# First full raw-Bass version of the short-conv / pooling / squared-ReLU trunk: streamed weights, float32r hi/lo products, hand-placed semaphores

A Trainium2 kernel in raw Bass, reviewed for correctness before it was run.

## The reference

~~~python
import jax, jax.numpy as jnp
from jax import lax
import numpy as np
D_MODEL = 2048
BATCH = 1
SEQ = 256
DEPTH = 1
D_MIX = D_MODEL
D_CONV = D_MIX // 2
CONV_HEADS = 16
D_POOL = D_MIX - D_CONV
POOL_WINDOWS = (2, 4, 8, 16)
N_POOL_GROUPS = len(POOL_WINDOWS)
POOL_GROUP_DIM = D_POOL // N_POOL_GROUPS
CONV_WIDTH = 3
D_IN_PROJ = 3 * D_CONV + D_POOL
D_FF = 4 * D_MODEL
EPS = 1e-6
kernel_name = "hybrid_shortconv_pool_sqrelu_trunk"
def _rmsnorm(x, g):
    xf = x.astype(jnp.float32)
    r = lax.rsqrt(jnp.mean(xf * xf, axis=-1, keepdims=True) + EPS)
    return (xf * r).astype(x.dtype) * g
def _short_conv_mixer(b, c, xt, conv_w):
    u = c * xt
    s = u.shape[1]
    u_pad = jnp.pad(u, ((0, 0), (CONV_WIDTH - 1, 0), (0, 0)))
    conv = conv_w[0] * u_pad[:, 0:s] + conv_w[1] * u_pad[:, 1:s + 1] + conv_w[2] * u_pad[:, 2:s + 2]
    return b * conv
def _pool_mixer(v, pool_w, pool_scale):
    bsz, s, _ = v.shape
    vg = v.reshape(bsz, s, N_POOL_GROUPS, POOL_GROUP_DIM)
    csum = jnp.cumsum(vg.astype(jnp.float32), axis=1)
    pos = jnp.arange(s, dtype=jnp.float32)
    outs = []
    for g, w in enumerate(POOL_WINDOWS):
        cs = csum[:, :, g]
        lagged = jnp.pad(cs[:, :s - w], ((0, 0), (w, 0), (0, 0)))
        count = jnp.minimum(pos + 1.0, float(w))[None, :, None]
        mean = (cs - lagged) / count
        outs.append(mean.astype(v.dtype) - vg[:, :, g])
    d = jnp.stack(outs, axis=2)
    y = jnp.einsum('bsgc,gcd->bsgd', d, pool_w).reshape(bsz, s, D_POOL)
    return y * pool_scale
def setup_inputs(seed: int = 0) -> dict:
    key = jax.random.key(seed)
    ks = jax.random.split(key, 12)
    f32 = jnp.float32
    x = jax.random.normal(ks[0], (BATCH, SEQ, D_MODEL), f32)
    w_in = jax.random.normal(ks[1], (DEPTH, D_MODEL, D_IN_PROJ), f32) * D_MODEL ** -0.5
    conv_w = jax.random.normal(ks[2], (DEPTH, CONV_WIDTH, D_CONV), f32) * CONV_WIDTH ** -0.5
    pool_w = jax.random.normal(ks[3], (DEPTH, N_POOL_GROUPS, POOL_GROUP_DIM, POOL_GROUP_DIM), f32) * POOL_GROUP_DIM ** -0.5
    pool_scale = 1.0 + 0.1 * jax.random.normal(ks[4], (DEPTH, D_POOL), f32)
    w_out = jax.random.normal(ks[5], (DEPTH, D_MIX, D_MODEL), f32) * D_MIX ** -0.5
    norm_mix = 1.0 + 0.05 * jax.random.normal(ks[6], (DEPTH, D_MODEL), f32)
    norm_mlp = 1.0 + 0.05 * jax.random.normal(ks[7], (DEPTH, D_MODEL), f32)
    w_up = jax.random.normal(ks[8], (DEPTH, D_MODEL, D_FF), f32) * D_MODEL ** -0.5
    w_down = jax.random.normal(ks[9], (DEPTH, D_FF, D_MODEL), f32) * D_FF ** -0.5
    norm_final = 1.0 + 0.05 * jax.random.normal(ks[10], (D_MODEL,), f32)
    return {"x": x, "w_in": w_in, "conv_w": conv_w, "pool_w": pool_w, "pool_scale": pool_scale,
            "w_out": w_out, "norm_mix": norm_mix, "norm_mlp": norm_mlp, "w_up": w_up,
            "w_down": w_down, "norm_final": norm_final}
def reference(x, w_in, conv_w, pool_w, pool_scale, w_out, norm_mix, norm_mlp, w_up, w_down, norm_final):
    for l in range(DEPTH):
        h = _rmsnorm(x, norm_mix[l])
        proj = jnp.einsum('bsd,de->bse', h, w_in[l])
        b = proj[..., 0:D_CONV]
        c = proj[..., D_CONV:2 * D_CONV]
        xt = proj[..., 2 * D_CONV:3 * D_CONV]
        v = proj[..., 3 * D_CONV:]
        y_conv = _short_conv_mixer(b, c, xt, conv_w[l])
        y_pool = _pool_mixer(v, pool_w[l], pool_scale[l])
        y = jnp.concatenate([y_conv, y_pool], axis=-1)
        x = x + jnp.einsum('bse,ed->bsd', y, w_out[l])
        h = _rmsnorm(x, norm_mlp[l])
        u = jax.nn.relu(jnp.einsum('bsd,df->bsf', h, w_up[l]))
        x = x + jnp.einsum('bsf,fd->bsd', u * u, w_down[l])
    return _rmsnorm(x, norm_final)
_drawn_inputs = setup_inputs
def setup_inputs(seed=0):
    import zlib
    import numpy as np
    out = dict(_drawn_inputs(seed))
    spreads = {}
    factors = {}
    for name, (base, spread) in spreads.items():
        noise = np.random.default_rng([zlib.crc32(name.encode()), seed]).standard_normal(out[name].shape)
        drawn = base * np.exp(spread * noise) if base else spread * noise
        out[name] = __import__('jax').numpy.asarray(drawn.astype(out[name].dtype))
    for name, factor in factors.items():
        out[name] = (out[name] * factor).astype(out[name].dtype)
    return out
~~~

## The kernel

A first version; none has passed the check yet.

The kernel computes the whole layer on one core with features on partitions and tokens on the free axis. The weights `w_in`, `w_out`, `w_up` and `w_down` stream through a four-chunk buffer in 44 blocks of 512 output columns. Each weight and activation is split into a float32r high part and a remainder, so that one 512-wide matmul plus one 256-wide correction gives near-fp32 products. RMS scales are applied per token after the products, and pooling, convolution and residual work are fitted between blocks while PSUM alternates between two sets of four banks.

~~~python
import concourse.bass as bass
from concourse import mybir
from contextlib import ExitStack
import numpy as np
D = 2048
S = 256
P = 128
D_CONV = D_POOL = D // 2
WINDOWS = (2, 4, 8, 16)
GROUP = D_POOL // len(WINDOWS)
D_FF = 4 * D
EPS = 1e-6
KT = D // P
NT = 4
BLOCK_COLS = NT * P
CHUNKS = 4
CK = KT // CHUNKS
CHUNK_W = CK * BLOCK_COLS
IN_BLOCKS = (3 * D_CONV + D_POOL) // BLOCK_COLS
OUT_BLOCKS = D // BLOCK_COLS
PARTS = D_FF // D
PART_BLOCKS = 2 * OUT_BLOCKS
FIRST_OUT = IN_BLOCKS
FIRST_UP = FIRST_OUT + OUT_BLOCKS
BLOCKS = FIRST_UP + PARTS * PART_BLOCKS
POOL_JOBS = 2
POOL_AFTER = 4
PAD = max(WINDOWS) // 2
EDGE = max(WINDOWS)
G_MIX, G_MLP, G_FINAL = 0, KT, 2 * KT
CONV_W = 3 * KT
POOL_SCALE = CONV_W + 3 * (KT // 2)
EDGE_INV = POOL_SCALE + KT // 2
PARAMS = EDGE_INV + len(WINDOWS) * EDGE
def turn(n):
    return n if isinstance(n, int) and n < POOL_AFTER else n + POOL_JOBS
def build(nc, x_t, w_stream, pool_w, params, out):
    F32, F32R = mybir.dt.float32, mybir.dt.float32r
    ALU, ACT = mybir.AluOpType, mybir.ActivationFunctionType
    ctx = ExitStack()
    with ctx:
        def sb(name, shape, dt=F32):
            return ctx.enter_context(nc.sbuf_tensor(name, shape, dt))
        def sem(name):
            return ctx.enter_context(nc.semaphore(name))
        w_raw = sb("w_raw", [P, CHUNKS, CHUNK_W])
        w_hi = sb("w_hi", [P, CHUNKS, CHUNK_W], F32R)
        w_lo = sb("w_lo", [P, CHUNKS, CHUNK_W], F32R)
        x = sb("x", [P, KT, S])
        act_a = sb("act_a", [P, KT, 2 * S], F32R)
        act_b = sb("act_b", [P, KT, 2 * S], F32R)
        v_mem = sb("v_mem", [P, (KT // 2) * (PAD + S)])
        c_mem = sb("c_mem", [P, (KT // 2) * (2 + S)])
        win = sb("win", [P, 2, 2, PAD + S])
        cross = sb("cross", [P, NT, S])
        val = sb("val", [P, NT, S])
        inv_rms = sb("inv_rms", [P, S])
        mean_of = sb("mean_of", [P, P])
        prm = sb("prm", [P, PARAMS])
        ps = ctx.enter_context(nc.psum_tensor("ps", [P, 2 * NT, 2 * S], F32))
        v = v_mem[:, :].rearrange("p (k s) -> p k s", k=KT // 2)
        conv = v
        squares = v_mem[:, 0:2 * NT * S].rearrange("p (k s) -> p k s", k=2 * NT)
        u = c_mem[:, :].rearrange("p (k s) -> p k s", k=KT // 2)
        pool_raw = c_mem[:, 0:CHUNK_W]
        pool_hi = act_b[:, 8:12, :]
        pool_lo = act_b[:, 12:16, :]
        params_loaded = sem("params_loaded")
        pool_w_loaded = sem("pool_w_loaded")
        x_loaded = [sem(f"x_loaded{c}") for c in range(CHUNKS)]
        piece_loaded = [sem(f"piece_loaded{k}") for k in range(CK - 1)]
        raw_loaded = [sem(f"raw_loaded{c}") for c in range(CHUNKS)]
        piece_hi = sem("piece_hi")
        piece_lo = sem("piece_lo")
        hi_ready = sem("hi_ready")
        lo_ready = sem("lo_ready")
        chunk_used = sem("chunk_used")
        cross_ready = sem("cross_ready")
        summed = sem("summed")
        x_hi_ready = sem("x_hi_ready")
        x_lo_ready = sem("x_lo_ready")
        act_hi_ready = sem("act_hi_ready")
        act_ready = sem("act_ready")
        value_ready = sem("value_ready")
        squares_ready = sem("squares_ready")
        squares_added = sem("squares_added")
        mean_ready = sem("mean_ready")
        rms_ready = sem("rms_ready")
        inv_rms_ready = sem("inv_rms_ready")
        x_updated = sem("x_updated")
        x_scaled = sem("x_scaled")
        normed = sem("normed")
        gated = sem("gated")
        taps = sem("taps")
        window_step = sem("window_step")
        diff_ready = sem("diff_ready")
        diff_hi = sem("diff_hi")
        diff_act = sem("diff_act")
        pool_hi_ready = sem("pool_hi_ready")
        pool_w_ready = sem("pool_w_ready")
        pool_done = sem("pool_done")
        consts_set = sem("consts_set")
        v_pads_zero = sem("v_pads_zero")
        u_pads_zero = sem("u_pads_zero")
        out_ready = sem("out_ready")
        out_stored = sem("out_stored")
        def bank_halves(parity, half):
            return ps[:, NT * parity:NT * parity + NT, half * S:(half + 1) * S]
        def hi(a, k0, k1):
            return a[:, k0:k1, 0:S]
        def lo(a, k0, k1):
            return a[:, k0:k1, S:2 * S]
        def col(c):
            return prm[:, c:c + 1]
        block = ctx.enter_context(nc.Block())
        @block.sync
        def _(sp):
            def load_x(c):
                sp.dma_start(x[:, CK * c:CK * c + CK, :], x_t[:, CK * c:CK * c + CK, :])\
                  .then_inc(x_loaded[c], 16)
            load_x(0)
            for k in range(CK):
                piece = slice(BLOCK_COLS * k, BLOCK_COLS * (k + 1))
                sp.dma_start(w_raw[:, 0, piece], w_stream[0, :, piece])\
                  .then_inc(piece_loaded[k] if k < CK - 1 else raw_loaded[0], 16)
            for c in range(1, CHUNKS):
                load_x(c)
                sp.dma_start(w_raw[:, c, :], w_stream[c, :, :]).then_inc(raw_loaded[c], 16)
            with sp.Fori(1, BLOCKS) as n:
                for c in range(CHUNKS):
                    sp.wait_ge(lo_ready, 4 * n + (c - 3))
                    sp.dma_start(w_raw[:, c, :], w_stream[bass.ds(4 * n + c, 1), :, :]
                                 .rearrange("a p w -> (a p) w")).then_inc(raw_loaded[c], 16)
            for j in range(NT):
                sp.wait_ge(out_ready, j + 1)
                sp.dma_start(out[:, NT * j:NT * j + NT, :], x[:, NT * j:NT * j + NT, :])\
                  .then_inc(out_stored, 16)
            sp.wait_ge(out_stored, 16 * NT)
        @block.gpsimd
        def _(pool):
            pool.memset(mean_of[:, :], 1.0 / D).then_inc(consts_set, 1)
            pool.memset(win[:, :, :, 0:PAD], 0.0).then_inc(consts_set, 1)
            pool.wait_ge(pool_w_ready, 1)
            pool.memset(u[:, :, 0:2], 0.0).then_inc(u_pads_zero, 1)
            pool.wait_ge(inv_rms_ready, 1)
            pool.memset(v[:, :, 0:PAD], 0.0).then_inc(v_pads_zero, 1)
        @block.tensor
        def _(pe):
            def pair(bank, weights_hi, weights_lo, act, first, last):
                if last:
                    pe.matmul(ps[:, bank, 0:S], weights_lo, act[:, 0:S], start=False, stop=False)
                mm = pe.matmul(ps[:, bank, :], weights_hi, act, start=first, stop=last)
                if not last:
                    mm = pe.matmul(ps[:, bank, 0:S], weights_lo, act[:, 0:S], start=False, stop=False)
                return mm
            def products(src, c, k, t, nts=range(NT)):
                kt = CK * c + k
                for nt in nts:
                    at = BLOCK_COLS * k + P * nt
                    mm = pair(NT * (t % 2) + nt, w_hi[:, c, at:at + P], w_lo[:, c, at:at + P],
                              src[:, kt, :], kt == 0, kt == KT - 1)
                return mm
            def gemm_block(n, src, half, acts_before=None, mean_in_last_bank=0):
                if not (isinstance(n, int) and n < 2):
                    pe.wait_ge(summed, turn(n) - 1)
                for c in range(CHUNKS):
                    if acts_before is not None:
                        pe.wait_ge(act_ready, acts_before + (c + 1))
                    pe.wait_ge(lo_ready, 4 * n + (c + 1))
                    for k in range(CK):
                        if mean_in_last_bank and c == 0 and k == 0:
                            products(src, c, k, half, range(NT - 1))
                            pe.wait_ge(rms_ready, mean_in_last_bank)
                            products(src, c, k, half, range(NT - 1, NT))
                        else:
                            mm = products(src, c, k, half)
                    mm.then_inc(chunk_used, 1)
            def mean_square(r, bank):
                pe.wait_ge(squares_added, 3 * (r + 1))
                for q in range(NT):
                    mm = pe.matmul(ps[:, bank, 0:S], mean_of[:, :], squares[:, q, :],
                                   start=(q == 0), stop=(q == NT - 1))
                mm.then_inc(mean_ready, 1)
            def pool_job(j):
                pe.wait_ge(diff_act, 2 * j + 2)
                pe.wait_ge(summed, POOL_AFTER + j - 1)
                for g in (2 * j, 2 * j + 1):
                    for dt in range(2):
                        bank = NT * (j % 2) + 2 * (g % 2) + dt
                        for kc in range(2):
                            at = S * kc + P * dt
                            mm = pair(bank, pool_hi[:, g, at:at + P], pool_lo[:, g, at:at + P],
                                      act_b[:, 2 * g + kc, :], kc == 0, kc == 1)
                mm.then_inc(pool_done, 1)
            for c in range(CHUNKS):
                if c > 0:
                    pe.wait_ge(lo_ready, c + 1)
                for k in range(CK):
                    if c == 0:
                        if k < CK - 1:
                            pe.wait_ge(piece_lo, k + 1)
                        else:
                            pe.wait_ge(lo_ready, 1)
                    pe.wait_ge(x_lo_ready, CK * c + k + 1)
                    mm = products(act_a, c, k, 0)
                mm.then_inc(chunk_used, 1)
            pe.wait_ge(consts_set, 2)
            mean_square(0, 2 * NT - 1)
            gemm_block(1, act_a, 1, mean_in_last_bank=1)
            gemm_block(2, act_a, 0)
            gemm_block(3, act_a, 1)
            pe.wait_ge(pool_w_ready, 1)
            for j in range(POOL_JOBS):
                pool_job(j)
            with pe.Fori(0, 2) as i:
                gemm_block(2 * i + POOL_AFTER, act_a, 0)
                gemm_block(2 * i + (POOL_AFTER + 1), act_a, 1)
            with pe.Fori(0, 2) as i:
                gemm_block(2 * i + FIRST_OUT, act_b, 0, 0)
                gemm_block(2 * i + (FIRST_OUT + 1), act_b, 1, 0)
            gemm_block(FIRST_UP, act_a, 0, 4)
            mean_square(1, 2 * NT - 1)
            gemm_block(FIRST_UP + 1, act_a, 1, mean_in_last_bank=2)
            gemm_block(FIRST_UP + 2, act_a, 0)
            gemm_block(FIRST_UP + 3, act_a, 1)
            with pe.Fori(0, 2) as i:
                gemm_block(2 * i + (FIRST_UP + 4), act_b, 0, 8)
                gemm_block(2 * i + (FIRST_UP + 5), act_b, 1, 8)
            with pe.Fori(1, PARTS) as p:
                with pe.Fori(0, 2) as i:
                    n = 2 * i + PART_BLOCKS * p + FIRST_UP
                    gemm_block(n, act_a, 0)
                    gemm_block(n + 1, act_a, 1)
                with pe.Fori(0, 2) as i:
                    n = 2 * i + PART_BLOCKS * p + (FIRST_UP + 4)
                    gemm_block(n, act_b, 0, 4 * p + 8)
                    gemm_block(n + 1, act_b, 1, 4 * p + 8)
            mean_square(2, 0)
        @block.scalar
        def _(act):
            act.dma_start(prm[:, :], params[:, :]).then_inc(params_loaded, 16)
            act.dma_start(pool_raw, pool_w[:, :]).then_inc(pool_w_loaded, 16)
            def split(n, c):
                act.wait_ge(raw_loaded[c], 16 * n + 16)
                if not (isinstance(n, int) and n == 0):
                    act.wait_ge(chunk_used, 4 * n + (c - 3))
                act.activation(w_hi[:, c, :], w_raw[:, c, :], ACT.Copy).then_inc(hi_ready, 1)
            def take_cross(t, parity):
                if not (isinstance(t, int) and t == 0):
                    act.wait_ge(summed, t)
                act.activation(cross[:, :, :], bank_halves(parity, 1), ACT.Copy).then_inc(cross_ready, 1)
            def take_block(n, parity):
                act.wait_ge(chunk_used, 4 * n + 4)
                take_cross(turn(n), parity)
            def section(n, before_last=None, parity=1):
                for c in range(CHUNKS - 1):
                    split(n, c)
                if before_last:
                    take_block(n - 1, parity)
                    before_last()
                split(n, CHUNKS - 1)
            def nothing():
                pass
            def act_b_hi(values, k0):
                def go():
                    act.wait_ge(value_ready, values)
                    act.activation(hi(act_b, k0, k0 + NT), val[:, :, :], ACT.Copy)\
                       .then_inc(act_hi_ready, 1)
                return go
            def square(r, q):
                if q >= 2:
                    act.wait_ge(squares_added, 3 * r + q - 1)
                at = 0 if q == 0 else NT
                act.activation(squares[:, at:at + NT, :], x[:, NT * q:NT * q + NT, :], ACT.Square)\
                   .then_inc(squares_ready, 1)
            def root(r, bank):
                act.wait_ge(mean_ready, r + 1)
                act.activation(inv_rms[:, :], ps[:, bank, 0:S], ACT.Sqrt, bias=EPS, scale=1.0)\
                   .then_inc(rms_ready, 1)
            def x_tiles(c):
                act.wait_ge(x_loaded[c], 16)
                for k in range(CK * c, CK * c + CK):
                    act.activation(act_a[:, k, 0:S], x[:, k, :], ACT.Copy, scale=col(G_MIX + k))\
                       .then_inc(x_hi_ready, 1)
            act.wait_ge(params_loaded, 16)
            act.wait_ge(x_loaded[0], 16)
            for k in range(CK):
                act.activation(act_a[:, k, 0:S], x[:, k, :], ACT.Copy, scale=col(G_MIX + k))\
                   .then_inc(x_hi_ready, 1)
                piece = slice(BLOCK_COLS * k, BLOCK_COLS * (k + 1))
                act.wait_ge(piece_loaded[k] if k < CK - 1 else raw_loaded[0], 16)
                act.activation(w_hi[:, 0, piece], w_raw[:, 0, piece], ACT.Copy)\
                   .then_inc(piece_hi if k < CK - 1 else hi_ready, 1)
            for c in range(1, CHUNKS):
                x_tiles(c)
                split(0, c)
            act.wait_ge(pool_w_loaded, 16)
            act.activation(pool_hi, pool_raw.rearrange("p (g w) -> p g w", g=4), ACT.Copy)\
               .then_inc(pool_hi_ready, 1)
            for q in range(4):
                square(0, q)
            def diffs(j):
                for g in (2 * j, 2 * j + 1):
                    act.wait_ge(diff_ready, g + 1)
                    act.activation(hi(act_b, 2 * g, 2 * g + 2), val_diff(g), ACT.Copy)\
                       .then_inc(diff_hi, 1)
            def val_diff(g):
                return win[:, g % 2, :, PAD:PAD + S]
            for c in range(CHUNKS - 1):
                split(1, c)
            root(0, 2 * NT - 1)
            take_block(0, 0)
            split(1, CHUNKS - 1)
            diffs(0)
            section(2, nothing, 1)
            diffs(1)
            section(3, nothing, 0)
            for c in range(CHUNKS - 1):
                split(4, c)
            take_block(3, 1)
            for j in range(POOL_JOBS):
                act.wait_ge(pool_done, j + 1)
                take_cross(POOL_AFTER + j, j)
                act.wait_ge(summed, POOL_AFTER + j + 1)
                for i in range(NT):
                    mm = act.activation(act_b[:, NT * j + i, 0:S], val[:, i, :], ACT.Copy,
                                        scale=col(POOL_SCALE + NT * j + i))
                mm.then_inc(act_hi_ready, 1)
                if j == 0:
                    split(4, CHUNKS - 1)
            section(5, nothing, 0)
            section(6, nothing, 1)
            section(7, act_b_hi(1, 8), 0)
            section(8, act_b_hi(2, 12), 1)
            def new_x(j):
                def go():
                    act.wait_ge(x_updated, j + 1)
                    for i in range(NT * j, NT * j + NT):
                        a = act.activation(act_a[:, i, 0:S], x[:, i, :], ACT.Copy,
                                           scale=col(G_MLP + i))
                    a.then_inc(act_hi_ready, 1)
                    square(1, j)
                return go
            for j in range(OUT_BLOCKS):
                section(FIRST_OUT + 1 + j, new_x(j), j % 2)
            def up_down(n, p):
                for j in range(3):
                    section(n + (1 + j), act_b_hi(4 * p + (3 + j), NT * j), j % 2)
                section(n + 4, act_b_hi(4 * p + 6, NT * 3), 1)
                for j in range(3):
                    section(n + (5 + j), nothing, j % 2)
            n = FIRST_UP
            for c in range(CHUNKS - 1):
                split(n + 1, c)
            root(1, 2 * NT - 1)
            take_block(n, 0)
            act_b_hi(3, 0)()
            split(n + 1, CHUNKS - 1)
            for j in range(1, 4):
                section(n + (1 + j), act_b_hi(3 + j, NT * j), j % 2)
            for j in range(3):
                section(n + (5 + j), nothing, j % 2)
            with act.Fori(1, PARTS) as p:
                n = PART_BLOCKS * p + FIRST_UP
                section(n, nothing, 1)
                up_down(n, p)
            for q in range(4):
                if q == 3:
                    take_block(BLOCKS - 1, 1)
                act.wait_ge(x_updated, 4 * PARTS + q + 1)
                square(2, q)
                for i in range(NT * q, NT * q + NT):
                    if i == NT * q:
                        act.wait_ge(squares_ready, 8 + q + 1)
                    a = act.activation(x[:, i, :], x[:, i, :], ACT.Copy, scale=col(G_FINAL + i))
                a.then_inc(x_scaled, 1)
            root(2, 0)
        @block.vector
        def _(dve):
            def split(n, c):
                dve.wait_ge(hi_ready, 4 * n + (c + 1))
                dve.tensor_tensor(out=w_lo[:, c, :], in0=w_raw[:, c, :],
                                  in1=w_hi[:, c, :].bitcast(F32), op=ALU.subtract)\
                   .then_inc(lo_ready, 1)
            def add_halves(t, parity):
                dve.wait_ge(cross_ready, t + 1)
                dve.tensor_tensor(out=val[:, :, :], in0=bank_halves(parity, 0),
                                  in1=cross[:, :, :], op=ALU.add).then_inc(summed, 1)
                dve.wait_ge(summed, t + 1)
            def section(n, before_last=None, parity=1):
                for c in range(CHUNKS - 1):
                    split(n, c)
                if before_last:
                    add_halves(turn(n - 1), parity)
                    before_last()
                split(n, CHUNKS - 1)
            def by_token():
                return inv_rms[:, None, :].to_broadcast([P, NT, S])
            def times_inv_rms(count, to):
                dve.tensor_tensor(out=to, in0=val[:, :, :], in1=by_token(), op=ALU.mult)\
                   .then_inc(normed, 1)
                dve.wait_ge(normed, count)
            def lo_of_val(count, k0):
                dve.wait_ge(act_hi_ready, count)
                dve.tensor_tensor(out=lo(act_b, k0, k0 + NT), in0=val[:, :, :],
                                  in1=hi(act_b, k0, k0 + NT).bitcast(F32), op=ALU.subtract)\
                   .then_inc(act_ready, 1)
            def lo_of_scaled(to, src, c):
                return dve.scalar_tensor_tensor(out=to[:, S:2 * S], in0=src, scalar=col(c),
                                                in1=to[:, 0:S].bitcast(F32),
                                                op0=ALU.mult, op1=ALU.subtract)
            def add_squares(r, q):
                dve.wait_ge(squares_ready, 4 * r + q + 1)
                if q >= 2:
                    dve.wait_ge(squares_added, 3 * r + q - 1)
                if q:
                    dve.tensor_tensor(out=squares[:, 0:NT, :], in0=squares[:, 0:NT, :],
                                      in1=squares[:, NT:2 * NT, :], op=ALU.add)\
                       .then_inc(squares_added, 1)
            def invert(r):
                dve.wait_ge(rms_ready, r + 1)
                dve.reciprocal(inv_rms[:, :], inv_rms[:, :]).then_inc(inv_rms_ready, 1)
                dve.wait_ge(inv_rms_ready, r + 1)
            def x_tile(k):
                dve.wait_ge(x_hi_ready, k + 1)
                lo_of_scaled(act_a[:, k, :], x[:, k, :], G_MIX + k).then_inc(x_lo_ready, 1)
            for k in range(CK):
                x_tile(k)
                piece = slice(BLOCK_COLS * k, BLOCK_COLS * (k + 1))
                if k < CK - 1:
                    dve.wait_ge(piece_hi, k + 1)
                else:
                    dve.wait_ge(hi_ready, 1)
                dve.tensor_tensor(out=w_lo[:, 0, piece], in0=w_raw[:, 0, piece],
                                  in1=w_hi[:, 0, piece].bitcast(F32), op=ALU.subtract)\
                   .then_inc(piece_lo if k < CK - 1 else lo_ready, 1)
            for c in range(1, CHUNKS):
                for k in range(CK * c, CK * c + CK):
                    x_tile(k)
                split(0, c)
            dve.wait_ge(pool_hi_ready, 1)
            dve.tensor_tensor(out=pool_lo, in0=pool_raw.rearrange("p (g w) -> p g w", g=4),
                              in1=pool_hi.bitcast(F32), op=ALU.subtract).then_inc(pool_w_ready, 1)
            for q in range(4):
                add_squares(0, q)
            steps = [0]
            def window(op):
                op.then_inc(window_step, 1)
                steps[0] += 1
                dve.wait_ge(window_step, steps[0])
            def diff(g):
                vg = v[:, 2 * g:2 * g + 2, :]
                src, to = vg, 0
                n_steps = g + 1
                to = (g + 1 + n_steps - 1) % 2
                for i in range(n_steps):
                    shift = 1 << i
                    dst = win[:, to, :, :]
                    window(dve.tensor_tensor(out=dst[:, :, PAD:PAD + S], in0=src[:, :, PAD:PAD + S],
                                             in1=src[:, :, PAD - shift:PAD + S - shift], op=ALU.add))
                    src, to = dst, 1 - to
                d = win[:, g % 2, :, :]
                edge_inv = prm[:, EDGE_INV + EDGE * g:EDGE_INV + EDGE * (g + 1)]
                edge_inv = edge_inv[:, None, :].to_broadcast([P, 2, EDGE])
                window(dve.tensor_tensor(out=d[:, :, PAD:PAD + EDGE], in0=src[:, :, PAD:PAD + EDGE],
                                         in1=edge_inv, op=ALU.mult))
                window(dve.tensor_tensor(out=d[:, :, PAD:PAD + EDGE], in0=d[:, :, PAD:PAD + EDGE],
                                         in1=vg[:, :, PAD:PAD + EDGE], op=ALU.subtract))
                dve.scalar_tensor_tensor(out=d[:, :, PAD + EDGE:PAD + S],
                                         in0=src[:, :, PAD + EDGE:PAD + S],
                                         scalar=1.0 / WINDOWS[g], in1=vg[:, :, PAD + EDGE:PAD + S],
                                         op0=ALU.mult, op1=ALU.subtract).then_inc(diff_ready, 1)
                dve.wait_ge(diff_hi, g + 1)
                dve.tensor_tensor(out=lo(act_b, 2 * g, 2 * g + 2), in0=d[:, :, PAD:PAD + S],
                                  in1=hi(act_b, 2 * g, 2 * g + 2).bitcast(F32), op=ALU.subtract)\
                   .then_inc(diff_act, 1)
            def v_block(j):
                def go():
                    if j == 0:
                        dve.wait_ge(v_pads_zero, 1)
                        dve.wait_ge(consts_set, 2)
                    times_inv_rms(j + 1, v[:, NT * j:NT * j + NT, PAD:PAD + S])
                return go
            for c in range(CHUNKS - 1):
                split(1, c)
            invert(0)
            add_halves(0, 0)
            v_block(0)()
            split(1, CHUNKS - 1)
            diff(0)
            diff(1)
            section(2, v_block(1), 1)
            diff(2)
            diff(3)
            def c_block(j):
                def go():
                    if j == 0:
                        dve.wait_ge(u_pads_zero, 1)
                    times_inv_rms(3 + j, u[:, NT * j:NT * j + NT, 2:2 + S])
                return go
            def xt_block(j):
                def go():
                    times_inv_rms(5 + j, val[:, :, :])
                    uj = u[:, NT * j:NT * j + NT, :]
                    dve.tensor_tensor(out=uj[:, :, 2:2 + S], in0=uj[:, :, 2:2 + S],
                                      in1=val[:, :, :], op=ALU.mult).then_inc(gated, 1)
                    dve.wait_ge(gated, j + 1)
                    for tap in range(3):
                        for i in range(NT * j, NT * j + NT):
                            w = col(CONV_W + (KT // 2) * tap + i)
                            to = conv[:, i, PAD:PAD + S]
                            if tap == 0:
                                op = dve.tensor_scalar(to, u[:, i, 0:S], w, None, op0=ALU.mult)
                            else:
                                op = dve.scalar_tensor_tensor(out=to, in0=u[:, i, tap:tap + S],
                                                              scalar=w, in1=to,
                                                              op0=ALU.mult, op1=ALU.add)
                        op.then_inc(taps, 1)
                        dve.wait_ge(taps, 3 * j + tap + 1)
                return go
            def b_block(j):
                def go():
                    times_inv_rms(7 + j, val[:, :, :])
                    dve.tensor_tensor(out=val[:, :, :], in0=val[:, :, :],
                                      in1=conv[:, NT * j:NT * j + NT, PAD:PAD + S], op=ALU.mult)\
                       .then_inc(value_ready, 1)
                    dve.wait_ge(value_ready, j + 1)
                    lo_of_val(3 + j, 8 + NT * j)
                return go
            section(3, c_block(0), 0)
            for c in range(CHUNKS - 1):
                split(4, c)
            add_halves(turn(3), 1)
            c_block(1)()
            for j in range(POOL_JOBS):
                add_halves(POOL_AFTER + j, j)
                dve.wait_ge(act_hi_ready, j + 1)
                for i in range(NT):
                    op = lo_of_scaled(act_b[:, NT * j + i, :], val[:, i, :],
                                      POOL_SCALE + NT * j + i)
                op.then_inc(act_ready, 1)
                if j == 0:
                    split(4, CHUNKS - 1)
            section(5, xt_block(0), 0)
            section(6, xt_block(1), 1)
            section(7, b_block(0), 0)
            section(8, b_block(1), 1)
            def add_to_x(count, j):
                xj = x[:, NT * j:NT * j + NT, :]
                dve.tensor_tensor(out=xj, in0=xj, in1=val[:, :, :], op=ALU.add)\
                   .then_inc(x_updated, 1)
            def new_x(j):
                def go():
                    add_to_x(j + 1, j)
                    dve.wait_ge(x_updated, j + 1)
                    dve.wait_ge(act_hi_ready, 4 + j + 1)
                    for i in range(NT * j, NT * j + NT):
                        op = lo_of_scaled(act_a[:, i, :], x[:, i, :], G_MLP + i)
                    op.then_inc(act_ready, 1)
                    add_squares(1, j)
                return go
            for j in range(OUT_BLOCKS):
                section(FIRST_OUT + 1 + j, new_x(j), j % 2)
            def up(p, j):
                def go():
                    times_inv_rms(4 * p + (9 + j), val[:, :, :])
                    dve.scalar_tensor_tensor(out=val[:, :, :], in0=val[:, :, :], scalar=0.0,
                                             in1=val[:, :, :], op0=ALU.max, op1=ALU.mult)\
                       .then_inc(value_ready, 1)
                    dve.wait_ge(value_ready, 4 * p + (3 + j))
                    lo_of_val(4 * p + (9 + j), NT * j)
                return go
            def down(p, j):
                def go():
                    add_to_x(None, j)
                return go
            n = FIRST_UP
            for c in range(CHUNKS - 1):
                split(n + 1, c)
            invert(1)
            add_halves(turn(n), 0)
            up(0, 0)()
            split(n + 1, CHUNKS - 1)
            for j in range(1, 4):
                section(n + (1 + j), up(0, j), j % 2)
            for j in range(3):
                section(n + (5 + j), down(0, j), j % 2)
            with dve.Fori(1, PARTS) as p:
                n = PART_BLOCKS * p + FIRST_UP
                section(n, down(p - 1, 3), 1)
                for j in range(4):
                    section(n + (1 + j), up(p, j), j % 2)
                for j in range(3):
                    section(n + (5 + j), down(p, j), j % 2)
            for q in range(4):
                if q == 3:
                    add_halves(turn(BLOCKS - 1), 1)
                    add_to_x(None, 3)
                add_squares(2, q)
            invert(2)
            for q in range(4):
                dve.wait_ge(x_scaled, q + 1)
                xq = x[:, NT * q:NT * q + NT, :]
                dve.tensor_tensor(out=xq, in0=xq, in1=by_token(), op=ALU.mult)\
                   .then_inc(out_ready, 1)
def blocks_of(w, order):
    w = w.reshape(CHUNKS, CK, P, -1, BLOCK_COLS)[:, :, :, order]
    return w.transpose(3, 0, 2, 1, 4).reshape(len(order) * CHUNKS, P, CHUNK_W)
def kernel(x, w_in, conv_w, pool_w, pool_scale, w_out, norm_mix, norm_mlp, w_up, w_down, norm_final):
    import concourse.bacc as bacc
    from concourse.bass_utils import run_bass_kernel_spmd
    x, w_in, conv_w, pool_w, pool_scale, w_out, norm_mix, norm_mlp, w_up, w_down, norm_final = (
        np.asarray(a) for a in (x, w_in, conv_w, pool_w, pool_scale, w_out, norm_mix, norm_mlp,
                                w_up, w_down, norm_final))
    def tiles(a):
        return a.reshape(-1, P).T
    stream = [blocks_of(w_in[0], [6, 7, 2, 3, 4, 5, 0, 1])]
    stream.append(blocks_of(np.concatenate([w_out[0][D_CONV:], w_out[0][:D_CONV]]), [0, 1, 2, 3]))
    for p in range(PARTS):
        stream.append(blocks_of(w_up[0][:, D * p:D * (p + 1)], [0, 1, 2, 3]))
        stream.append(blocks_of(w_down[0][D * p:D * (p + 1)], [0, 1, 2, 3]))
    edge_inv = np.array([[1.0 / min(t + 1, w) for t in range(EDGE)] for w in WINDOWS], np.float32)
    arrays = {
        "x_t": np.ascontiguousarray(x[0].T.reshape(KT, P, S).transpose(1, 0, 2)),
        "w_stream": np.concatenate(stream),
        "pool_w": np.ascontiguousarray(
            pool_w[0].reshape(len(WINDOWS), 2, P, GROUP).transpose(2, 0, 1, 3).reshape(P, CHUNK_W)),
        "params": np.ascontiguousarray(np.concatenate(
            [tiles(norm_mix[0]), tiles(norm_mlp[0]), tiles(norm_final),
             tiles(conv_w[0][0]), tiles(conv_w[0][1]), tiles(conv_w[0][2]), tiles(pool_scale[0]),
             np.broadcast_to(edge_inv.reshape(1, -1), (P, edge_inv.size))], axis=1)),
    }
    nc = bacc.Bacc("TRN2", target_bir_lowering=False, num_devices=1)
    F32 = mybir.dt.float32
    ins = [nc.dram_tensor(name, a.shape, F32, kind="ExternalInput").ap() for name, a in arrays.items()]
    out = nc.dram_tensor("out", (P, KT, S), F32, kind="ExternalOutput").ap()
    build(nc, *ins, out)
    r = run_bass_kernel_spmd(nc, [arrays], core_ids=[0])
    got = r.results[0]["out"]
    return np.ascontiguousarray(got.transpose(1, 0, 2).reshape(D, S).T).reshape(1, S, D)
~~~

## The check

The check is the build for the chip, then a run in the instruction-level simulator with its race detector on. The run must end, and the outputs must be finite and agree with the reference within bounds. The ways it can end:

A. it passes
B. a data race: two accesses to the same memory (SBUF, PSUM or DRAM) that nothing orders, a PSUM bank conflict among them
C. a semaphore race: a wait that different increments can meet, or an increment or clear that is not ordered with a wait and can change what the wait sees
D. deadlock or hang: instructions wait on each other for ever, whether the build finds the cycle, the simulator stops, or the run times out
E. NaN or inf turns up in an output or on the way
F. wrong values: finite, but they differ from the reference by more than the check allows
G. a read of memory that was never written or still holds another tile's data, or an access out of bounds
H. the build refuses the kernel: no space, an operand or instruction that the hardware rules do not allow, or a check of the builder such as low-precision accumulation
I. the chip stops the program with an error

## The review, before the run

**Weight stream.** SP refills `w_raw[:, c, :]` after `lo_ready >= 4n+c-3`, which is the DVE split of chunk (n-1, c). That split follows the ACT read through `hi_ready`. ACT overwrites `w_hi` after `chunk_used >= 4n+c-3`, which is PE's last matmul on (n-1, c). The DVE write of `w_lo` follows that through `hi_ready`. Each `raw_loaded[c]` has one DMA in flight, and the pieces of chunk 0 have their own semaphores. Safe.

**PSUM.** Turns are blocks 0–3 as 0–3, pool jobs as 4 and 5, and block n≥4 as n+2, so turn parity equals bank parity throughout. PE waits `summed >= turn(n)-1`, meaning the turn two back has been summed. The pool jobs wait for 3 and 4, and block 4 waits for 5. ACT rewrites `cross` after `summed >= t`. The total is 46 turns, and the last is `turn(43)` = 45.

**Borrowed banks.**
- Mean 0 uses bank 7 before block 1, and `rms_ready` holds back only nt=3.
- Mean 1 uses bank 7 after block 11. `squares_added >= 6` comes from `add_squares(1, 3)`, which DVE issues after `add_halves(13, 1)`.
- Mean 2 uses bank 0 after turn 44 has been summed.

All three are ordered. Each accumulation opens with a whole-bank `start`; on the last k, `pair` issues the correction first, so `stop` covers all 512 columns.

**Counts.**
- `act_hi_ready` and `act_ready`: 2 for pool, 2 for conv, 4 for new x, then 4 per part. The waits at 0, 4, 8 and 4p+8 plus c+1 match.
- `normed` reaches 8 before the MLP, and `up` starts at 9.
- `value_ready` is 2+4p+j+1, which matches `4 * p + (3 + j)`.
- `x_updated` is 4+16=20, and the tail waits for 17..20.
- `squares_added` is 3 per norm.

**Aliases.**
- `squares` / `v` / `conv`: v is written after `rms_ready`, so after PE has read the squares. The second use of the squares follows `value_ready >= 2`, the last conv read.
- `pool_raw` / `u`: the pads are cleared after `pool_w_ready`.
- `pool_hi` and `pool_lo` in act_b[8:16] are overwritten only after ACT has waited for `pool_done` 2.
- `act_a` is rewritten after block 8, so after every in-projection read. `act_b` is rewritten by `up` only after the previous down blocks.

**val and inv_rms.** ACT's reads of val end before the DVE subtraction, which waits on `act_hi_ready`. ACT rewrites inv_rms only after seeing a `value_ready` that follows its last use.

**Same-engine reads on DVE.** Dependent steps wait on their own semaphores, `summed`, `normed`, `gated`, `taps`, `window_step` and `value_ready` among them. Groups of four operations that signal only on the last rely on in-order completion.

**Pooling.** `to` always starts at 1, so the final sum lands in win[(g+1)%2] and `d` is win[g%2], the other buffer. The largest shift is 8=PAD, and both sets of pads are zeroed. The first 16 tokens use the exact counts.

**Deadlock.** ACT and DVE walk the same section order. ACT `root(0)` needs squares that are finished before `split(1, …)`. `act_ready` 4 needs block 7 only. In the tail, ACT's q=3 cross precedes the `x_updated` 20 that it then waits for. No cycle found.

**Layouts and numerics.** `blocks_of` gives row 128(4c+k)+p. The order [6,7,2,3,4,5,0,1] is v, c, xt, b, and w_out has its pool rows first to match act_b. Deferring the RMS scale is exact, since the projection is linear. The MLP applies it before `max`/`mult`.

**Space and rules.** SBUF totals 211,456 bytes per partition. The Trainium skill's SBUF page gives about 208 KiB usable, so it fits with about 1.3 KiB spare. PSUM is exactly full. GpSimd touches no PSUM, and `add_halves` has one PSUM input.

**Least trusted.** The build side: `bias=EPS` given as a float to `Sqrt`, register-valued waits in nested `Fori`, and the thin SBUF margin. The skill's ScalarE page allows an immediate bias. Next comes the bank 7 loan, which depends on DVE program order rather than a direct wait.

Chances: A 0.68, B 0.07, C 0.02, D 0.04, E 0.01, F 0.04, G 0.02, H 0.11, I 0.01.

Forecast: A

## The result

The version failed with a data race.

~~~text
RaceCondition: Single-core race (core 0)
WRITE(val) without proper synchronization with prior op READ(val) which is DVE instruction #79, but this WRITE is only synchronized with DVE instructions through #78.
Prior Instruction I-3701 : DVE TensorScalarPtr wait:S[act_hi_ready]>=1 out=[dt.float32r@act_b_set+256:[[8192, 128], [1, 256]]] in=[dt.float32@val_set:[[1024, 128], [1, 256]], dt.float32@prm_set+72:[[144, 128], [1, 1]], dt.float32@act_b_set:[[8192, 128], [1, 256]]] op0=AluOpType.mult reverse0=False op1=AluOpType.subtract reverse1=False apply_transpose=False is_tensor_scalar_addr=False is_scalar_tensor_tensor=True is_tensor_tensor_scan=False negate_second_output=False 
Current Instruction I-3708 : DVE TensorTensor wait:S[cross_ready]>=6 out=[dt.float32@val_set:[[1024, 128], [1, 1024]]] in=[dt.float32@ps_set+2048:[[4096, 128], [512, 4], [1, 256]], dt.float32@cross_set:[[1024, 128], [1, 1024]]] op=AluOpType.add  update:S[summed]++1
~~~

## The repair

A later version passed the same check. Against the failing version:

~~~diff
--- before.py
+++ after.py
@@ -405,6 +405,7 @@
                 dve.tensor_tensor(out=lo(act_b, k0, k0 + NT), in0=val[:, :, :],
                                   in1=hi(act_b, k0, k0 + NT).bitcast(F32), op=ALU.subtract)\
                    .then_inc(act_ready, 1)
+                dve.wait_ge(act_ready, count)
             def lo_of_scaled(to, src, c):
                 return dve.scalar_tensor_tensor(out=to[:, S:2 * S], in0=src, scalar=col(c),
                                                 in1=to[:, 0:S].bitcast(F32),
@@ -474,6 +475,7 @@
                 dve.tensor_tensor(out=lo(act_b, 2 * g, 2 * g + 2), in0=d[:, :, PAD:PAD + S],
                                   in1=hi(act_b, 2 * g, 2 * g + 2).bitcast(F32), op=ALU.subtract)\
                    .then_inc(diff_act, 1)
+                dve.wait_ge(diff_act, g + 1)
             def v_block(j):
                 def go():
                     if j == 0:
@@ -539,6 +541,7 @@
                     op = lo_of_scaled(act_b[:, NT * j + i, :], val[:, i, :],
                                       POOL_SCALE + NT * j + i)
                 op.then_inc(act_ready, 1)
+                dve.wait_ge(act_ready, j + 1)
                 if j == 0:
                     split(4, CHUNKS - 1)
             section(5, xt_block(0), 0)
@@ -549,10 +552,10 @@
                 xj = x[:, NT * j:NT * j + NT, :]
                 dve.tensor_tensor(out=xj, in0=xj, in1=val[:, :, :], op=ALU.add)\
                    .then_inc(x_updated, 1)
+                dve.wait_ge(x_updated, count)
             def new_x(j):
                 def go():
                     add_to_x(j + 1, j)
-                    dve.wait_ge(x_updated, j + 1)
                     dve.wait_ge(act_hi_ready, 4 + j + 1)
                     for i in range(NT * j, NT * j + NT):
                         op = lo_of_scaled(act_a[:, i, :], x[:, i, :], G_MLP + i)
@@ -572,7 +575,7 @@
                 return go
             def down(p, j):
                 def go():
-                    add_to_x(None, j)
+                    add_to_x(4 * p + (5 + j), j)
                 return go
             n = FIRST_UP
             for c in range(CHUNKS - 1):
@@ -595,7 +598,7 @@
             for q in range(4):
                 if q == 3:
                     add_halves(turn(BLOCKS - 1), 1)
-                    add_to_x(None, 3)
+                    add_to_x(4 * PARTS + 4, 3)
                 add_squares(2, q)
             invert(2)
             for q in range(4):
~~~

## Which parts matter

Each of these was run through the same check:

- only the part of the repair at lines 408 to 408 (from `def lo_of_scaled(to, src, c):`) of the failing version: failed with a data race, as before
- only the part of the repair at lines 477 to 477 (from `def v_block(j):`) of the failing version: failed with a data race, as before
- only the part of the repair at lines 542 to 542 (from `if j == 0:`) of the failing version: passed the check
- only the part of the repair at lines 555 to 555 (from `dve.wait_ge(x_updated, j + 1)`) of the failing version: failed with a data race, as before
- only the part of the repair at lines 575 to 598 (from `add_to_x(None, j)`) of the failing version: failed with a data race, as before

## Why

**The instructions.** The message's write waits for `cross_ready` >= 6 and reads PSUM at `ps_set+2048`, the start of bank 4. That is `add_halves(POOL_AFTER + j, j)` at j = 1, turn 5. The read waits for `act_hi_ready` >= 1 and takes `prm_set+72`. `POOL_SCALE` is 48 + 3·8 = 72, so it is `lo_of_scaled` at j = 0, i = 0.

Counting DVE compute instructions from 1 gives this order:
- #78 is `add_halves(4, 0)`.
- #79 to #82 are the four `lo_of_scaled` operations that read `val`.
- #83 is `split(4, CHUNKS - 1)`.
- #84 is the write of `val` in `add_halves(5, 1)`.

**What DVE knows at #84.** After #78, DVE waits `summed >= 5`. It then waits for `act_hi_ready` 1, for `hi_ready` 20 and for `cross_ready` 6, all raised by ACT.

Before raising `cross_ready` to 6, ACT passes `pool_done >= 2` and `summed >= 5`. The latter is again #78. PE raises `pool_done` after `pe.wait_ge(diff_act, 2 * j + 2)` and `pe.wait_ge(summed, POOL_AFTER + j - 1)`, which is 4 here.

The refill and split of chunk (4, 3) look back to `lo_ready` 16 and `chunk_used` 16, which are earlier still. #82 does raise `act_ready`, but nobody on this path waits for it. DVE's knowledge therefore ends at #78, as the message says.

**Why ordinary blocks do not race.** There `add_halves` waits for a cross that follows `act.wait_ge(chunk_used, 4 * n + 4)`. PE reaches that count only after `lo_ready` 4n+4, raised by `split(n, CHUNKS - 1)`. In `section` that split stands after the previous block's reads of `val`. The order thus returns to DVE through PE and ACT. Pool jobs use no streamed weights, so they bypass this route.

By the same trace, the j = 1 readers are open too, against `add_halves(turn(4), 0)` in section 5. Its cross needs `lo_ready` 20, and that split was issued at j = 0, before those readers. The tool stopped at the first pair, so this second one was not reported.

**The repair.** The line that removes the fault is `dve.wait_ge(act_ready, j + 1)` after the pool loop's `op.then_inc(act_ready, 1)`. Run alone, it passed. Only the pool jobs have raised `act_ready` by then, so the counts 1 and 2 are exact. Each wait puts the last of four readers, and by in-order completion the other three, before the next write. It covers both trips. It is a real ordering edge and silences nothing. It cannot deadlock, because DVE issues the increment before the wait.

**The rest.** The added waits in `lo_of_val` and `diff`, the removal of the wait from `new_x`, and the changed counts passed to `add_to_x` each failed alone with a data race as before. The new wait inside `add_to_x` was not run by itself. The pass with the pool line alone shows that none of these was needed for the check.

**Not settled.** No run isolates the j = 1 pair; a wait at j = 0 only was not run.

## On a chip

Harm on a chip is not shown: this is an earlier Vector read against a later Vector write with four Vector instructions between them (one for the last reader, #82). The same-engine data hazards measured between instructions on the Trainium skill's "VectorE: DVE Perf Modes" page are reads after writes, which one intervening operation removed; that page measures no write after read between two instructions, and no chip run was shown. Nothing shown points beyond the checker's objection.

## The review in hindsight

The step that fell short is "ACT's reads of val end before the DVE subtraction, which waits on `act_hi_ready`." That is true, but it settled ACT's readers and stopped. The DVE subtraction reads `val` as well, and what orders that read before the next `add_halves` was never asked. The paragraph "Same-engine reads on DVE" treats only steps that consume a result, so write-after-read on one engine was left out.

"Groups of four operations that signal only on the last rely on in-order completion" is sound for a waiter on that signal. It was not checked that DVE, the next writer, had such a wait.

The code would have shown it. Tracing `cross_ready` 6 backwards gives `pool_done`, `diff_act` and `summed`, and none of these counts depends on the `lo_of_scaled` group. The same trace for an ordinary block ends in `lo_ready` 4n+4, after the readers. The review listed the pool jobs as turns 4 and 5 but did not notice that they lack this `lo_ready` link. B received 0.07.

## What to carry to other kernels

In raw Bass with a race detector, a buffer rewritten by the engine that last read it still needs an ordering edge, such as a wait on an increment raised by the reader (or by a later instruction, where the engine completes in order) or a chain that returns through other engines. Write that chain out for each rewrite of a scratch tile. Where a special step is slotted between regular trips, check that it keeps every link of the chain; here the pool jobs skipped `lo_ready`, and one wait on `act_ready` replaced it.
